# A change to a kernel

A Trainium2 kernel in raw Bass. Each change is traced through the code before it is run; then its result is given, and at the end why.

## The inputs

From the reference program:

~~~python
D_MODEL = 1024
BATCH = 1
SEQ = 128
DEPTH = 1
DEC_BATCH = 1
DEC_SEQ = 1024
PAST_LEN = 256
GRID_W = 64
W_A = 256
W_B = 256
W_C = 512
HEAD_C = 64
H_C = W_C // HEAD_C
D_MIX = W_A + W_B + W_C
CONV_A = 3
CONV_B = 31
LORA_W = 64
LORA_A = 64
N_DIR = 2
OFF_B = 4 * W_A
OFF_C = OFF_B + 3 * W_B
SHIFT_W = 3 * W_C + N_DIR * LORA_W + N_DIR * LORA_A
OFF_G = OFF_C + SHIFT_W
D_IN = OFF_G + W_C
RMS_EPS = 1e-6
LN_EPS = 1e-5
GN_EPS = 64e-5
kernel_name = "hybrid_conv_rwkv7_flow_step"
_drawn_inputs = setup_inputs
def setup_inputs(seed: int = 0) -> dict:
    key = jax.random.key(seed)
    ks = jax.random.split(key, 32)
    nrm = lambda i, shape, s: jax.random.normal(ks[i], shape, jnp.float32) * s
    L = DEPTH
    return {
        'x_prompt': nrm(0, (BATCH, SEQ, D_MODEL), 1.0),
        'x_sample': nrm(1, (DEC_BATCH, DEC_SEQ, D_MODEL), 1.0),
        'c': nrm(2, (DEC_BATCH, D_MODEL), 1.0),
        'state_rwkv': nrm(3, (DEC_BATCH, DEPTH, N_DIR, H_C, HEAD_C, HEAD_C), 0.3),
        'c_ctx': nrm(4, (D_MODEL,), 1.0),
        'ada_w': nrm(5, (L, D_MODEL, 3 * D_MODEL), 0.5 * D_MODEL ** -0.5),
        'ada_b': nrm(6, (L, 3 * D_MODEL), 0.02),
        'g_pre': 1.0 + nrm(7, (L, D_MODEL), 0.05),
        'g_post': 1.0 + nrm(8, (L, D_MODEL), 0.05),
        'w_in': nrm(9, (L, D_MODEL, D_IN), D_MODEL ** -0.5),
        'conv_a': nrm(10, (L, CONV_A, W_A), CONV_A ** -0.5),
        'conv_b': nrm(11, (L, CONV_B, W_B), CONV_B ** -0.5),
        'conv_b_bias': nrm(12, (L, W_B), 0.02),
        'ln_b_g': 1.0 + nrm(13, (L, W_B), 0.05),
        'ln_b_b': nrm(14, (L, W_B), 0.02),
        'mu': jax.random.uniform(ks[15], (L, SHIFT_W), jnp.float32, 0.1, 0.9),
        'w0': jax.random.uniform(ks[16], (L, N_DIR, W_C), jnp.float32, -4.0, 1.0),
        'w2': nrm(17, (L, N_DIR, LORA_W, W_C), 0.1 * LORA_W ** -0.5),
        'a0': nrm(18, (L, N_DIR, W_C), 0.5),
        'a2': nrm(19, (L, N_DIR, LORA_A, W_C), 0.1 * LORA_A ** -0.5),
        'k_k': 0.85 + nrm(20, (L, W_C), 0.05),
        'k_a': 1.0 + nrm(21, (L, W_C), 0.05),
        'r_k': nrm(22, (L, H_C, HEAD_C), 0.1),
        'gn_g': 1.0 + nrm(23, (L, W_C), 0.05),
        'gn_b': nrm(24, (L, W_C), 0.02),
        'w_out': nrm(25, (L, D_MIX, D_MODEL), D_MIX ** -0.5),
    }
def setup_inputs(seed=0):
    import zlib
    import numpy as np
    out = dict(_drawn_inputs(seed))
    spreads = {}
    factors = {'state_rwkv': 7.734,
     'g_post': 3.986,
     'conv_b_bias': 8.0,
     'ln_b_g': 8.0,
     'ln_b_b': 49.869,
     'w2': 4.072,
     'gn_g': 5.306,
     'gn_b': 24.182}
    for name, (base, spread) in spreads.items():
        noise = np.random.default_rng([zlib.crc32(name.encode()), seed]).standard_normal(out[name].shape)
        drawn = base * np.exp(spread * noise) if base else spread * noise
        out[name] = __import__('jax').numpy.asarray(drawn.astype(out[name].dtype))
    for name, factor in factors.items():
        out[name] = (out[name] * factor).astype(out[name].dtype)
    return out
~~~

## The kernel

This version passes the check below. Parts that the changes do not touch are left out, as marked.

~~~python
from contextlib import ExitStack
import concourse.bass as bass
from concourse import mybir
ALU = mybir.AluOpType
ACT = mybir.ActivationFunctionType
F32 = mybir.dt.float32
F32R = mybir.dt.float32r
P = 128
D_MODEL = 1024
KT = D_MODEL // P
SEQ, DEC_SEQ = 128, 1024
GRID_W = 64
ROWS = DEC_SEQ // GRID_W
TP, TS = 2, 132
W = TS + DEC_SEQ + 2
NB = 3
NC = W // NB
D_MIX = 1024
CONV_A, CONV_B = 3, 31
HEAD = 64
C = 64
PAIRS = 4
LEVELS = 6
E_HALF = 0.6065306597126334
RMS_EPS, LN_EPS, GN_EPS, KK_EPS = 1e-6, 1e-5, 64e-5, 1e-12
VEC_ROWS = {}
# ... lines 27 to 36 stand in the diff
          ("mix", 7), ("mix", 8), ("mix", 9), ("mix", 10), ("mix", 11), ("mix", 12), ("mix", 13)]
TILES = [kind for kind, _ in PIECES for _ in range(2)]
MIX0 = TILES.index("mix")
MIXES = TILES.count("mix")
RING = 3
PIECE = 2048
N_ADA = KT
GATE_AFTER = 1
GATES = KT // 2
LOADS = []
for _n in range(len(PIECES)):
    LOADS.append(("z", _n))
# ... lines 49 to 58 stand in the diff
    return LOADS.index((kind, k)) // RING
def evicted(by, i):
    return 2 * EVICT_BY[:i + 1].count(by)
def hybrid_step_kernel(nc, x_prompt, x_sample, c, state_rwkv, c_ctx, ada_w, ada_b, g_pre, g_post, w_in,
                       conv_a, conv_b, conv_b_bias, ln_b_g, ln_b_b, mu, w0, w2, a0, a2, k_k, k_a,
                       r_k, gn_g, gn_b, w_out, y_prompt, y_sample, new_state):
    ctx = ExitStack()
    with ctx:
# ... lines 67 to 79 left out
        ps = ctx.enter_context(nc.psum_tensor("ps", [P, 8, 512], F32))
# ... lines 81 to 88 left out
        vT, kT, rT, kkT = (zc[:, 4 * n:4 * n + 4, :] for n in range(4))
# ... lines 90 to 95 left out
        vec = sb("vec", N_VEC)
        cb = sb("cb", N_CB)
# ... lines 98 to 101 left out
        shf = sb("shf", KT, 2)
        scl = sb("scl", KT, 2)
        small = sb("small", 36)
        epst = sb("epst", 4)
        lvl = sb("lvl", LEVELS, C)
        eye = sb("eye", P)
# ... lines 108 to 112 left out
        tri = sb("tri", 2, 3, C)
        w2s = sb("w2s", 512)
        a2s = sb("a2s", 512)
        def carve(start=0):
            at = [start]
            def take(*shape):
# ... lines 119 to 125 left out
                    return v
                names = "abcd"[:len(shape)]
                return v.rearrange(f"p ({' '.join(names)}) -> p {' '.join(names)}",
# ... lines 129 to 135 stand in the diff
        state_in = state_rwkv[0, 0].rearrange("d (a g) v k -> d g v a k", g=2)
        take = carve()
        ring = take(RING, PIECE)
        rounds = take(2, PIECE)
        lo2 = take(4, W)
        raw = take(2, W)
        nsum = take(W)
        ones = take(P)
        back = take(4, P)
        kn = take(W)
        w_rest = rounded("weights_rest", arena_at, RING, PIECE)
        w_round = rounded("weights_rounded", arena_at + 4 * RING * PIECE, 2, PIECE)
        lo2_r = rounded("input_rest_2", arena_at + 4 * (RING + 2) * PIECE, 4, W)
        kk_r = rounded("input_rest_1", zc_at + 4 * 12 * W, 4, W)
        hi_of_h = rounded("input_rounded", hT_at, KT, W)
        lo_full = [kkT[:, k, :] if k < 4 else lo2[:, k - 4, :] for k in range(KT)]
        lo_of_h = [kk_r[:, k, :] if k < 4 else lo2_r[:, k - 4, :] for k in range(KT)]
        T = zc[:, 0:8, :]
        xa, ya = rT, zc[:, 16:18, :]
# ... lines 155 to 161 stand in the diff
        grow, gpost = zc[:, 16, 0:256], zc[:, 17, 0:256]
        blocks = raw[:, 1, 0:7 * P].rearrange("p (l j) -> p l j", l=7)
        triw = nsum[:, 0:4 * P].rearrange("p (l j) -> p l j", l=4)
        ss, rs = small[:, 0:9], small[:, 9:18]
        part1 = ExitStack()
        def sem1(name):
            s = part1.enter_context(nc.semaphore(name))
            sems1.append(s.num)
            return s
        sems1 = []
        s_vec = sem1("vectors_landed")
        s_w2 = sem1("lora_landed")
        s_x = [sem1(f"x_landed_{g}") for g in range(len(GROUPS))]
        s_adab = sem1("ada_b_landed")
        s_wl = [sem1(f"weights_landed_{i}") for i in range(RING)]
        s_al = [sem1(f"ada_landed_{k}") for k in range(KT)]
        s_wu = sem1("weights_used")
        s_wh = sem1("weights_rounded")
        s_wo1 = sem1("weights_rest_ready")
        s_hf = sem1("hT_copied_full")
        s_hfa = sem1("hT_last_block_full")
        s_hs = sem1("hT_rest_ready")
# ... lines 184 to 186 left out
        s_const = sem1("constants_built")
# ... lines 188 to 191 left out
        s_pclear = sem1("row_banks_cleared")
        s_ct = sem1("modulation_transposed")
        s_vt = sem1("vectors_transposed")
        s_vc = sem1("vectors_copied")
# ... lines 196 to 204 stand in the diff
        s_xc = [sem1("xT_copied_by_act"), sem1("xT_copied_by_dve")]
        s_ha = sem1("hT_rounded")
        s_z = sem1("tile_projected")
# ... lines 208 to 235 left out
        s_sb = sem1("yb_spilled")
        s_sg = sem1("gate_c_spilled")
        def xT_half(i, half):
# ... lines 239 to 247 stand in the diff
            return ps[:, NB * (j % 2):NB * (j % 2) + NB, 0:NC]
        def as3(a):
            return a.rearrange("p (n w) -> p n w", n=NB)
        def read_by(j):
            i = j - TILES.index(TILES[j])
            if TILES[j] == "u2":
                i += TILES.count("gc")
            return {"u2": s_th, "u1": s_glu, "gb": s_gb, "xa": s_xa, "cg": s_cx, "bg": s_bg, "ga": s_ya,
                    "mix": s_raw, "gc": s_gc}[TILES[j]], i + 1
        with nc.Block() as block:
            @block.sync
            def _(sp):
                def flat(a):
# ... lines 261 to 274 stand in the diff
                    sp.dma_start(va[r0:r0 + n, :], flat(given[name]).rearrange("(r p) -> r p", p=P)).then_inc(s_c, 16)
# ... lines 276 to 297 stand in the diff
                    sp.wait_ge(ready, count)
                    sp.dma_start(mix_dram[first:first + 2].rearrange("m p w -> p m w"), tiles).then_inc(spilled, 16)
                for n, (kind, k) in enumerate(LOADS):
                    if n >= RING:
                        before, m = LOADS[n - RING]
                        used, per = {"gate": (s_gu, 1), "z": (s_z, 2)}[before]
                        sp.wait_ge(used, per * (m + 1))
                    elif n:
                        sp.wait_ge(s_wu, 6 + n)
# ... lines 307 to 328 left out
            def _(pool):
                n_pool = [0]
                def link(ins):
# ... lines 332 to 341 stand in the diff
                    link(pool.affine_select(out=m, in_=m, compare_op=ALU.is_ge, fill=0.0, base=0,
                                            pattern=[[-b, P // b], [0, b]], channel_multiplier=1))
                    link(pool.affine_select(out=m, in_=m, compare_op=ALU.is_ge, fill=0.0, base=b - 1,
# ... lines 345 to 350 stand in the diff
                    link(pool.tensor_copy(eyes[r, :], blocks[r, 0, r]))
                    link(pool.tensor_tensor(lvl[r, :, :], blocks[r, 1:7, r], blocks[r, 0:6, r], ALU.subtract))
                pool.memset(ones[:, :], 1.0 / 256)
                link(pool.memset(triw, 1.0))
# ... lines 355 to 387 stand in the diff
                    m = j - MIX0
                    if m >= 0:
                        if m:
                            pool.wait_ge(s_mix, m)
                        pool.wait_ge(s_raw, m + 1)
                        pool.tensor_tensor(nsum[:, 1:W - 1], raw[:, m % 2, 0:W - 2], raw[:, m % 2, 2:W], ALU.add).then_inc(s_sum, 1)
            @block.scalar
            def _(act):
                act.wait_ge(s_vc, 1)
# ... lines 397 to 404 stand in the diff
                        act.activation(xT_half(i, half), xbank(i, half).rearrange("p (k t) -> p k t", k=4),
                                       ACT.Copy).then_inc(s_xc[0], 1)
                for g, tiles in enumerate(GROUPS):
                    act.wait_ge(s_x[g], 16)
                    for i in tiles:
# ... lines 410 to 439 stand in the diff
                    if a:
                        act.wait_ge(s_ks, NB * a)
                    act.activation(zc[:, 17, :], kT[:, a, :], ACT.Square, scale=col("k_k", a)).then_inc(s_kq, 1)
                    r = slice(32 * a, 32 * a + 32)
                    for n in range(NB):
                        act.wait_ge(s_ks, NB * a + n + 1)
                        act.activation(kn[r, n * NC:(n + 1) * NC], ps[r, 6 + n % 2, 0:NC], ACT.Sqrt,
                                       bias=epst[r, 2:3]).then_inc(s_kd, 1)
                def layer_norm():
                    for n in range(NB):
# ... lines 450 to 453 left out
                        act.activation(kn[:, cut], ps[:, 7, 0:NC], ACT.Sqrt, bias=epst[:, 1:2]).then_inc(s_ls, 1)
                    for g in range(2):
                        act.wait_ge(s_lr, g + 1)
                        act.activation(T[:, 2 + g, :], T[:, g, :], ACT.Tanh, scale=0.5).then_inc(s_lt, 1)
                round_weights(1)
                for j, kind in enumerate(TILES):
                    h, z = j % 2, zbanks(j)
                    i = j - TILES.index(kind)
                    if kind in ("u2", "gb", "ga", "gc", "xa", "mix"):
                        act.wait_ge(s_z, j + 1)
                    if kind == "u2":
                        act.activation(as3(T[:, h, :]), z, ACT.Tanh, scale=0.5).then_inc(s_th, 1)
# ... lines 466 to 469 left out
                    elif kind == "xa":
                        act.activation(as3(xa[:, h, :]), z, ACT.Copy).then_inc(s_xa, 1)
                    elif kind == "ga":
                        act.activation(as3(xa[:, 2 + h, :]), z, ACT.Tanh, scale=0.5).then_inc(s_th, 1)
                    elif kind == "mix":
# ... lines 475 to 483 left out
                        act.activation(as3(raw[:, i % 2, :]), z, ACT.Copy).then_inc(s_raw, 1)
                    elif kind == "gc":
                        act.activation(as3(T[:, 4 + i, :]), z, ACT.Tanh, scale=0.5).then_inc(s_th, 1)
# ... lines 487 to 493 left out
                        act.wait_ge(s_mix, 13)
                        act.activation(lwT, lwT, ACT.Tanh).then_inc(s_lwt, 1)
            @block.tensor
# ... lines 497 to 503 stand in the diff
                    pe.wait_ge(s_xn, i + 1)
                    if i >= X_SLOTS:
                        pe.wait_ge(s_xc[EVICT_BY[i - X_SLOTS]], evicted(EVICT_BY[i - X_SLOTS], i - X_SLOTS))
                    for half in range(2):
                        for m in range(4):
                            k = 4 * half + m
# ... lines 510 to 536 stand in the diff
                        cut = slice(n * NC, (n + 1) * NC)
                        if n == 0:
# ... lines 539 to 541 left out
                        pe.matmul(ps[:, 6, 0:NC], ones[:, :], T[:, 4, cut], start=True, stop=False)
                        pe.matmul(ps[:, 6, 0:NC], ones[:, :], T[:, 5, cut], start=False, stop=True).then_inc(s_lm, 1)
                    if step > 0:
# ... lines 545 to 549 left out
                        pe.matmul(ps[:, 7, 0:NC], ones[:, :], T[:, 2, cut], start=True, stop=False)
                        pe.matmul(ps[:, 7, 0:NC], ones[:, :], T[:, 3, cut], start=False, stop=True).then_inc(s_lv, 1)
                def kk_norm(a):
                    pe.wait_ge(s_kq, a + 1)
                    for n in range(NB):
                        if n == 2:
                            pe.wait_ge(s_kd, NB * a + 1)
                        elif a:
# ... lines 558 to 584 stand in the diff
                        kk_norm(j - MIX0 - 6)
                    if b < NB - 1:
                        continue
# ... lines 588 to 595 stand in the diff
                                last = pe.matmul(ps[32 * b:32 * b + 2, 6, 0:256], mods[:, k, :], ring[:, slot_of("gate", g), at:at + 256],
                                                 start=(k == 0), stop=(k == KT - 1))
                        last.then_inc(s_gu, 1)
                pe.wait_ge(s_kr, 1)
                for a in range(PAIRS):
                    for n in range(NB):
                        at = NB * a + n
                        if at >= 2:
                            pe.wait_ge(s_kn, at - 1)
                        pe.matmul(ps[:, 6 + at % 2, 0:NC], back[:, a, :], kn[:, n * NC:(n + 1) * NC],
                                  start=True, stop=True).then_inc(s_kp, 1)
            @block.vector
            def _(dve):
                n_dve = [0]
                def link(ins):
                    n_dve[0] += 1
# ... lines 612 to 624 stand in the diff
                        dve.tensor_copy(xT_half(i, half), xbank(i, half).rearrange("p (k t) -> p k t", k=4)).then_inc(s_xc[1], 1)
                def normalise(g):
                    a, b = GROUPS[g][0], GROUPS[g][-1] + 1
                    dve.wait_ge(s_sd, g + 1)
# ... lines 629 to 686 stand in the diff
                taps_done = [0]
                def conv_some(n):
# ... lines 689 to 695 left out
                def conv_taps(g, first, last):
                    x, o = T[:, 2 + g, :], T[:, 4 + g, :]
                    order = [CONV_B // 2] + [t for t in range(CONV_B) if t != CONV_B // 2]
                    for t in order[first:last]:
# ... lines 700 to 704 left out
                        for at, n, step in ((TP, SEQ, 1), (TS, ROWS, GRID_W)):
                            lo, hi = max(0, -off), min(n, n - off)
# ... lines 707 to 715 left out
                def conv_a_half(g):
# ... lines 717 to 719 left out
                    for t, off in ((0, -1), (2, 1)):
# ... lines 721 to 723 left out
                        lo, hi = max(0, -off), GRID_W - max(0, off)
                        link(dve.scalar_tensor_tensor(out=og[:, :, lo:hi], in0=xg[:, :, lo + off:hi + off], scalar=w,
                                                      in1=og[:, :, lo:hi], op0=ALU.mult, op1=ALU.add))
                def layer_norm():
# ... lines 728 to 744 left out
                    for g in range(2):
                        dve.tensor_scalar(T[:, g, :], T[:, g, :], col("ln_b_g", g), col("ln_b_b", g),
                                          ALU.mult, ALU.add).then_inc(s_lr, 1)
# ... lines 748 to 753 left out
                def kk_ready():
                    for at in range(NB * PAIRS):
                        a, cut = at // NB, slice(at % NB * NC, at % NB * NC + NC)
                        dve.wait_ge(s_kp, at + 1)
                        dve.scalar_tensor_tensor(out=kkT[:, a, cut], in0=kT[:, a, cut], scalar=col("k_k", a),
                                                 in1=ps[:, 6 + at % 2, 0:NC], op0=ALU.mult, op1=ALU.mult).then_inc(s_kn, 1)
                for j, kind in enumerate(TILES):
                    h, z = j % 2, zbanks(j)
# ... lines 762 to 767 stand in the diff
                        dve.wait_ge(s_z, j + 1)
                    if kind == "u1":
                        dve.wait_ge(s_th, 5 + h)
                        dve.scalar_tensor_tensor(out=as3(T[:, 2 + h, :]), in0=as3(T[:, h, :]), scalar=1.0, in1=z,
                                                 op0=ALU.add, op1=ALU.mult).then_inc(s_glu, 1)
                    elif kind == "gb":
                        dve.wait_ge(s_th, 7 + h)
                        dve.scalar_tensor_tensor(out=as3(T[:, 6 + h, :]), in0=as3(T[:, 6 + h, :]), scalar=1.0, in1=z,
                                                 op0=ALU.add, op1=ALU.mult).then_inc(s_gb, 1)
# ... lines 777 to 868 left out
        lo, hi = slice(0, 64), slice(64, 128)
# ... lines 870 to 890 left out
        S = [take(2, PAIRS, C) for _ in range(2)]
# ... lines 892 to 916 left out
        with nc.Block() as block:
# ... lines 918 to 1104 left out
            def _(act):
# ... lines 1106 to 1114 left out
                def key_factor(n):
# ... lines 1116 to 1118 left out
                    for a in range(PAIRS):
                        act.activation(kd[:, :, a, :], av[:, :, a, :], ACT.Identity, bias=oka[:, a:a + 1],
                                       scale=hka[:, a:a + 1]).then_inc(q_f, 1)
# ... lines 1122 to 1340 left out
                def transpose_x(n, l):
                    dve.wait_ge(q_Q, 5 * n + l)
                    dve.transpose(X[n % 2], bank(1)).then_inc(q_X, 1)
# ... lines 1344 to 1405 left out
        XO = 3
# ... lines 1407 to 1413 left out
        back = take(4, P)
# ... lines 1415 to 1470 left out
        def rest_of_w_out(e, c):
            part = wo_part(c)
# ... lines 1473 to 1560 left out
                def products(i, k0, whole, rests, at):
                    for k in range(k0, k0 + 4):
                        if i == 0 and k % 2 == 0:
                            by = REST_OF_WO_BY[k // 2]
                            pe.wait_ge(f_wr[by], REST_OF_WO_BY[:k // 2 + 1].count(by))
                        hi, rest = (v[:, k % 4, at:at + P] for v in (whole, rests))
                        for b in range(2):
                            o, cut = ps[:, 2 * (i % 2) + b, :], slice(512 * b, 512 * b + 512)
                            pe.matmul(o, hi, wo_hi[:, k, cut], start=(k == 0), stop=False)
                            pe.matmul(o, hi, wo_lo[:, k, cut], start=False, stop=False)
                            last = pe.matmul(o, rest, wo_hi[:, k, cut], start=False, stop=(k == 7))
                    return last
# ... lines 1573 to 1594 left out
                def deviation(b):
                    act.wait_ge(f_pv, 4 * b + 4)
                    if b:
                        act.wait_ge(f_pr, 4 * b)
                    n = width(CUTS[b])
                    act.activation(sd[:, 0:n], ps[:, 6, 0:n], ACT.Sqrt, bias=epst[:, 3:4], scale=1.0 / HEAD).then_inc(f_sd, 1)
# ... lines 1601 to 1622 left out
                def round_inputs(b):
                    cut = BLOCKS[4 * b][1]
                    for n in range(4 * b, 4 * b + 4):
                        act.wait_ge(f_yc, n + 1)
                        act.activation(y_hi[:, n % 4, cut], y[:, n % 4, cut], ACT.Copy).then_inc(f_yh, 1)
                    if b:
                        act.wait_ge(f_bo, 4 * b + 4)
                        act.activation(yab_hi[:, :, cut], yab[:, :, cut], ACT.Copy).then_inc(f_ah, 1)
# ... lines 1631 to 1689 left out
                def normalise(n):
                    a, cut = BLOCKS[n]
                    dve.wait_ge(f_pr, n + 1)
                    dve.tensor_tensor(y[:, a, cut], y[:, a, cut], ps[:, (7, 4)[a % 2], 0:width(cut)], ALU.mult).then_inc(f_n, 1)
# ... lines 1694 to 1715 left out
                def rest(n):
                    a, cut = BLOCKS[n]
                    dve.wait_ge(f_yh, n + 1)
                    dve.tensor_tensor(y_lo[:, a, cut], y[:, a, cut], y_hi[:, a, cut].bitcast(F32), ALU.subtract).then_inc(f_yl, 1)
# ... lines 1720 to 1767 left out
~~~

## The check

Each version is built for the chip and then run in the instruction-level simulator with its race detector on. The run must end, and the outputs must be finite and agree with the reference within bounds. A version can fail by a data race, a semaphore race, a deadlock, NaN or inf, wrong values, a read of memory that it has not written, or a refusal by the build. The simulator fills memory that was never written with NaN and refuses most reads of bytes that still belong to an earlier tile.

## Change 1, to the kernel above

~~~diff
--- before.py
+++ after.py
@@ -27,10 +27,12 @@
 _n = 0
 for _name, _rows in (("c_ctx", 8), ("c", 8), ("g_pre", 8), ("conv_b_bias", 2), ("ln_b_g", 2), ("ln_b_b", 2),
                      ("mu", 14), ("w0", 8), ("a0", 8), ("k_k", 4), ("k_a", 4), ("r_k", 4), ("gn_g", 4),
-                     ("gn_b", 4), ("conv_a", 6)):
+                     ("gn_b", 4), ("conv_a", 6),
+                     ("b_shift", 8), ("b_scale", 8)):
     VEC_ROWS[_name] = (_n, _rows)
     _n += _rows
-N_VEC = _n
+N_ROWS = _n
+N_VEC = VEC_ROWS["b_shift"][0]
 N_CB = 2 * CONV_B
 N_C = VEC_ROWS["c_ctx"][1] + VEC_ROWS["c"][1]
 PIECES = [("gc", 14), ("gc", 15), ("u2", 5), ("u1", 4), ("gb", 6), ("xa", 0), ("cg", 2), ("bg", 1), ("ga", 3),
@@ -49,10 +51,10 @@
     if 0 <= _n - GATE_AFTER < GATES:
         LOADS.append(("gate", _n - GATE_AFTER))
 GROUPS = ((0,), (1, 2), (3, 4), (5, 6), (7, 8))
-H_CUTS = [(n, k) for n in range(NB) for k in range(KT)]
-EVICT_BY = [1, 1, 1, 1, 1, 0, 0, 0, 0]
+EVICT_BY = [1, 1, 1, 1, 0, 1, 0, 0, 0]
 X_SLOTS = 3
 BY_ACT = 2
+TOGETHER = KT - 2
 def slot_of(kind, k):
     return LOADS.index((kind, k)) % RING
 def turn_of(kind, k):
@@ -129,7 +131,9 @@
                                    **{names[i]: shape[i] for i in range(len(shape))})
             return take
         def cols(name):
-            return vec[:, VEC_ROWS[name][0]:VEC_ROWS[name][0] + VEC_ROWS[name][1]]
+            r0, n = VEC_ROWS[name]
+            at = r0 if r0 < N_VEC else r0 - N_VEC
+            return vec[:, at:at + n]
         def col(name, i):
             return cols(name)[:, i:i + 1]
         DIRS = range(2)
@@ -155,7 +159,8 @@
         va, vb = raw[:, 0, 0:P], raw[:, 0, P:2 * P]
         junk = kn[:, 16:16 + D_MODEL]
         spare = rT.rearrange("p a w -> p (a w)")
-        row, adab = spare[:, 0:512], spare[:, 512:1024]
+        row = spare[:, 0:512]
+        select = small[:, 34:36]
         hflat = hT[:, :, :].rearrange("p k w -> p (k w)")
         ada_at = [hflat[:, PIECE * k:PIECE * (k + 1)] for k in range(4)] + \
                  [spare[:, 1024:1024 + PIECE], rounds[:, 1, :], ring[:, 1, :], ring[:, 2, :]]
@@ -196,9 +201,9 @@
         s_tm = sem1("tanh_of_modulation")
         s_smod = sem1("silu_of_modulation")
         s_row = sem1("ada_rows_copied")
-        s_at = sem1("ada_transposed")
+        s_at = sem1("ada_turned")
+        s_sc = sem1("scale_and_shift_ready")
         s_ss = sem1("squares_summed")
-        s_ms = sem1("mean_square_ready")
         s_sd = sem1("x_deviation_ready")
         s_xn = sem1("x_normalised")
         s_xt = sem1("x_transposed")
@@ -239,9 +244,10 @@
             at = TP if i == 0 else TS + P * (i - 1)
             return (kkT, lo2)[half][:, 0:4, at:at + P]
         def xbank(i, half):
-            return ps[:, 1 + 2 * (i % X_SLOTS) + half, :]
-        def inside(n):
-            return max(TP, NC * n), min(W - 2, NC * (n + 1))
+            return ps[:, 2 * (i % X_SLOTS) + half, :]
+        BY_DVE_END = NC * BY_ACT
+        def turned(k):
+            return ps[:, 7, 256 + 4 * k:260 + 4 * k]
         def dest(m):
             return zc[:, m + 8 if m < 4 else m if m < 8 else m - 8 if m < 12 else m + 4, :]
         def zbanks(j):
@@ -261,14 +267,18 @@
                     names = "abcd"[:len(a.shape)]
                     return a if len(names) == 1 else a.rearrange(f"{' '.join(names)} -> ({' '.join(names)})")
                 def load_ada(k):
-                    sp.dma_start(ada_at[k], ada_w[0, k * P:(k + 1) * P, 0:2048]).then_inc(s_al[k], 16)
+                    for s in range(2):
+                        at = D_MODEL * s + P * k
+                        sp.dma_start(ada_at[k].rearrange("p (m s n) -> p s m n", m=KT, s=2)[:, s],
+                                     ada_w[0, :, at:at + P].rearrange("(m p) n -> p m n", p=P)).then_inc(s_al[k], 16)
                 def load_z(p):
                     at = 256 * PIECES[p][1]
                     sp.dma_start(ring[:, slot_of("z", p), :].rearrange("p (k n) -> p k n", k=KT),
                                  w_in[0, :, at:at + 256].rearrange("(k p) n -> p k n", p=P)).then_inc(s_wl[slot_of("z", p)], 16)
                 given = {"c_ctx": c_ctx, "c": c, "g_pre": g_pre, "conv_b_bias": conv_b_bias, "ln_b_g": ln_b_g,
                          "ln_b_b": ln_b_b, "mu": mu, "w0": w0, "a0": a0, "k_k": k_k, "k_a": k_a, "r_k": r_k,
-                         "gn_g": gn_g, "gn_b": gn_b, "conv_a": conv_a}
+                         "gn_g": gn_g, "gn_b": gn_b, "conv_a": conv_a, "b_shift": ada_b[:, 0:D_MODEL],
+                         "b_scale": ada_b[:, D_MODEL:2 * D_MODEL]}
                 xs = x_sample[0].rearrange("(i p) d -> p i d", p=P)
                 for name in ("c_ctx", "c"):
                     r0, n = VEC_ROWS[name]
@@ -276,22 +286,17 @@
                 sp.dma_start(xtok[:, 0, :], x_prompt[0]).then_inc(s_x[0], 16)
                 for g, tiles in enumerate(GROUPS[1:]):
                     sp.dma_start(xtok[:, tiles[0]:tiles[-1] + 1, :], xs[:, tiles[0] - 1:tiles[-1], :]).then_inc(s_x[g + 1], 16)
-                load_ada(0)
-                load_ada(1)
                 for name, (r0, n) in VEC_ROWS.items():
                     if name not in ("c_ctx", "c"):
                         sp.dma_start(va[r0:r0 + n, :], flat(given[name]).rearrange("(r p) -> r p", p=P)).then_inc(s_vec, 16)
                 sp.dma_start(vb[0:N_CB, :], conv_b.rearrange("a j (h p) -> (a j h) p", p=P)).then_inc(s_vec, 16)
+                load_z(0)
+                for k in range(KT):
+                    load_ada(k)
                 sp.wait_ge(s_clear, 1)
                 for s in range(2):
-                    sp.dma_start(adab[s:P:32, :], ada_b[:, 0:2048].rearrange("o (b n) -> (o b) n", n=512)).then_inc(s_adab, 16)
                     sp.dma_start(grow[s:P:32, :], ada_b[:, 2048:3072].rearrange("o (b n) -> (o b) n", n=256)).then_inc(s_adab, 16)
                     sp.dma_start(gpost[s:P:32, :], g_post.rearrange("o (b n) -> (o b) n", n=256)).then_inc(s_adab, 16)
-                for k in range(2, 6):
-                    load_ada(k)
-                load_z(0)
-                load_ada(6)
-                load_ada(7)
                 sp.dma_start(w2s[:, :], w2.rearrange("a n r d -> (a n r) d")).then_inc(s_w2, 16)
                 sp.dma_start(a2s[:, :], a2.rearrange("a n r d -> (a n r) d")).then_inc(s_w2, 16)
                 def spill(first, tiles, ready, count, spilled):
@@ -332,10 +337,20 @@
                     n_pool[0] += 1
                     ins.then_inc(s_pool, 1)
                     pool.wait_ge(s_pool, n_pool[0])
-                pool.memset(adab, 0.0)
                 pool.memset(grow, 0.0)
                 pool.memset(gpost, 0.0).then_inc(s_clear, 1)
                 link(pool.memset(blocks, 1.0))
+                def early():
+                    for n, e in enumerate((RMS_EPS, LN_EPS, KK_EPS, GN_EPS)):
+                        pool.memset(epst[:, n:n + 1], e)
+                    link(pool.memset(select, 0.0))
+                    for b in range(4):
+                        link(pool.affine_select(out=select, in_=select, compare_op=ALU.not_equal, fill=1.0, base=-32 * b,
+                                                pattern=[[-1, 2]], channel_multiplier=1))
+                    for v in (kkT, lo2):
+                        for a in (0, TS - 2, W - 2):
+                            last = pool.memset(v[:, 0:4, a:a + 2], 0.0)
+                    last.then_inc(s_const, 1)
                 for l in range(7):
                     b = 1 << l
                     m = blocks[:, l, :].rearrange("p (n b) -> p n b", b=b)
@@ -345,6 +360,7 @@
                                             pattern=[[b, P // b], [0, b]], channel_multiplier=-1))
                     if l == 0:
                         pool.tensor_copy(eye[:, :], blocks[:, 0, :]).then_inc(s_const, 1)
+                        early()
                 link(pool.tensor_copy(heads[:, :], blocks[:, 6, :]))
                 for half in range(2):
                     r = slice(64 * half, 64 * half + 64)
@@ -355,33 +371,20 @@
                 for n, (sign, base) in enumerate(((1, -1), (1, 0), (-1, -1), (-1, 0))):
                     link(pool.affine_select(out=triw[:, n, :], in_=triw[:, n, :], compare_op=ALU.is_ge, fill=0.0,
                                             base=base, pattern=[[sign, P]], channel_multiplier=-sign))
-                for d in range(2):
-                    for half in range(2):
-                        r = slice(64 * half, 64 * half + 64)
-                        for slot, kind in enumerate((0, 1, 0)):
-                            link(pool.tensor_copy(tri[r, d, slot, :], triw[r, 2 * d + kind, r]))
-                for n, e in enumerate((RMS_EPS, LN_EPS, KK_EPS, GN_EPS)):
-                    pool.memset(epst[:, n:n + 1], e)
-                link(pool.memset(back, 0.0))
-                link(pool.affine_select(out=back, in_=back, compare_op=ALU.not_equal, fill=1.0, base=0,
-                                        pattern=[[-32, 4], [-16, 2], [0, HEAD]], channel_multiplier=1))
-                link(pool.memset(kn[:, 0:16], 0.0))
-                for v in (kkT, lo2):
-                    pool.memset(v[:, 0:4, TS - 2:TS], 0.0)
-                for a in (0, W - 2):
-                    for v in (kk_r, lo2_r):
-                        last = pool.tensor_copy(v[:, :, a:a + 2], kn[:, 0:8].rearrange("p (k c) -> p k c", c=2))
-                last.then_inc(s_const, 1)
-                pool.wait_ge(s_wu, 4)
-                for a in (0, W - 2):
-                    last = pool.tensor_copy(hi_of_h[:, :, a:a + 2], kn[:, 0:16].rearrange("p (k c) -> p k c", c=2))
-                last.then_inc(s_const, 1)
                 def split_rest(p):
                     at = slot_of("z", p)
                     pool.wait_ge(s_wh, p + 1)
                     pool.tensor_tensor(w_rest[:, at, :], ring[:, at, :], w_round[:, p % 2, :].bitcast(F32),
                                        ALU.subtract).then_inc(s_wo1, 1)
                 split_rest(0)
+                for d in range(2):
+                    for half in range(2):
+                        r = slice(64 * half, 64 * half + 64)
+                        for slot, kind in enumerate((0, 1, 0)):
+                            link(pool.tensor_copy(tri[r, d, slot, :], triw[r, 2 * d + kind, r]))
+                link(pool.memset(back, 0.0))
+                pool.affine_select(out=back, in_=back, compare_op=ALU.not_equal, fill=1.0, base=0,
+                                   pattern=[[-32, 4], [-16, 2], [0, HEAD]], channel_multiplier=1).then_inc(s_const, 1)
                 for j in range(len(TILES)):
                     if j % 2 == 0 and j // 2 + 1 < len(PIECES):
                         split_rest(j // 2 + 1)
@@ -397,8 +400,10 @@
                 act.activation(small[:, 18:34], vec[:, 0:16], ACT.Tanh, scale=0.5).then_inc(s_tm, 1)
                 def deviation(g):
                     a, b = GROUPS[g][0], GROUPS[g][-1] + 1
-                    act.wait_ge(s_ms, g + 1)
-                    act.activation(ss[:, a:b], ss[:, a:b], ACT.Sqrt).then_inc(s_sd, 1)
+                    act.wait_ge(s_ss, b)
+                    if g == 0:
+                        act.wait_ge(s_const, 2)
+                    act.activation(ss[:, a:b], ss[:, a:b], ACT.Sqrt, bias=epst[:, 0:1], scale=1.0 / D_MODEL).then_inc(s_sd, 1)
                 def evict(i):
                     for half in range(2):
                         act.wait_ge(s_xt, 2 * i + half + 1)
@@ -410,30 +415,38 @@
                         if i:
                             act.wait_ge(s_ss, i)
                         act.activation(junk, xtok[:, i, :], ACT.Square, accum_out=ss[:, i:i + 1]).then_inc(s_ss, 1)
-                    if g != 1:
-                        deviation(max(g - 1, 0))
-                deviation(len(GROUPS) - 1)
-                for i in range(9):
-                    if EVICT_BY[i] == 0:
-                        evict(i)
+                    deviation(g)
                 def round_weights(p):
                     act.wait_ge(s_wl[slot_of("z", p)], 16 * (turn_of("z", p) + 1))
                     if p >= 2:
                         act.wait_ge(s_z, 2 * (p - 1))
                     act.activation(w_round[:, p % 2, :], ring[:, slot_of("z", p), :], ACT.Copy).then_inc(s_wh, 1)
-                act.wait_ge(s_const, 2)
+                def copy_rows(k):
+                    act.wait_ge(s_wu, k + 1)
+                    if k >= 2:
+                        act.wait_ge(s_at, k - 1)
+                    half = slice(256 * (k % 2), 256 * (k % 2) + 256)
+                    act.activation(row[:, half], ps[:, 6, half], ACT.Copy).then_inc(s_row, 1)
+                def round_inputs(k):
+                    act.wait_ge(s_hf, k + 1)
+                    act.activation(hi_of_h[:, k, 0:BY_DVE_END], lo_full[k][:, 0:BY_DVE_END], ACT.Copy).then_inc(s_ha, 1)
+                    if k == 0:
+                        act.wait_ge(s_xc[0], evicted(0, 8))
+                    act.activation(lo_full[k][:, BY_DVE_END:W - 2], lo_full[k][:, BY_DVE_END:W - 2], ACT.Identity,
+                                   bias=shf[:, k, 1:2], scale=scl[:, k, 1:2]).then_inc(s_hfa, 1)
+                    act.wait_ge(s_hfa, k + 1)
+                    act.activation(hi_of_h[:, k, BY_DVE_END:W], lo_full[k][:, BY_DVE_END:W], ACT.Copy).then_inc(s_ha, 1)
+                evict(4)
                 round_weights(0)
-                for at, (n, k) in enumerate(H_CUTS):
-                    lo, hi = inside(n)
-                    if n < BY_ACT:
-                        act.wait_ge(s_hf, at + 1)
-                    else:
-                        act.wait_ge(s_hfa, k + 1)
-                    act.activation(hi_of_h[:, k, lo:hi], lo_full[k][:, lo:hi], ACT.Copy).then_inc(s_ha, 1)
-                    if n == BY_ACT - 1:
-                        lo, hi = inside(BY_ACT)
-                        act.activation(lo_full[k][:, lo:hi], lo_full[k][:, lo:hi], ACT.Identity,
-                                       bias=shf[:, k, 1:2], scale=scl[:, k, 1:2]).then_inc(s_hfa, 1)
+                copy_rows(0)
+                evict(6)
+                copy_rows(1)
+                evict(7)
+                evict(8)
+                for k in range(KT):
+                    round_inputs(k)
+                    if k + 2 < KT:
+                        copy_rows(k + 2)
                 def kk_norm(a):
                     act.wait_ge(s_mix, 5 + a)
                     act.wait_ge(s_sa, 16)
@@ -497,7 +510,7 @@
             def _(pe):
                 pe.wait_ge(s_const, 1)
                 pe.wait_ge(s_c, 32)
-                pe.transpose(ps[:, 5, 0:N_C], va[0:N_C, :], eye[0:N_C, 0:N_C]).then_inc(s_ct, 1)
+                pe.transpose(ps[:, 7, 320:320 + N_C], va[0:N_C, :], eye[0:N_C, 0:N_C]).then_inc(s_ct, 1)
                 pe.wait_ge(s_smod, 1)
                 mods = smod[:, :].rearrange("p (s k) -> p k s", k=KT)
                 def transpose_x(i):
@@ -510,27 +523,40 @@
                             last = pe.transpose(xbank(i, half)[:, P * m:P * m + P], xtok[:, i, P * k:P * k + P], eye[:, :])
                         last.then_inc(s_xt, 1)
                 def modulate(k):
-                    pe.wait_ge(s_al[k], 16)
-                    for b in range(4):
-                        last = pe.matmul(ps[32 * b:32 * b + 2, 0, :], mods[:, k, :], ada_at[k][:, 512 * b:512 * b + 512],
-                                         start=(k == 0), stop=(k == KT - 1))
+                    pe.wait_ge(s_al[k], 32)
+                    if k:
+                        pe.wait_ge(s_row, k)
+                    half = slice(256 * (k % 2), 256 * (k % 2) + 256)
+                    for m in range(KT):
+                        b = 32 * (m % 4)
+                        last = pe.matmul(ps[b:b + 2, 6, half], mods[:, m, :], ada_at[k][:, 256 * m:256 * m + 256],
+                                         start=(m < 4), stop=(m >= 4))
                     last.then_inc(s_wu, 1)
-                for i in range(4):
+                def turn(k):
+                    pe.wait_ge(s_row, k + 1)
+                    if k:
+                        pe.wait_ge(s_sc, k)
+                    else:
+                        pe.wait_ge(s_vc, 3)
+                    for s in range(2):
+                        at = 256 * (k % 2) + P * s
+                        last = pe.matmul(turned(k)[:, 2 * s:2 * s + 2], row[:, at:at + P], select, start=True, stop=True)
+                    last.then_inc(s_at, 1)
+                for i in range(5):
+                    transpose_x(i)
+                pe.wait_ge(s_vec, 16 * (len(VEC_ROWS) - 1))
+                pe.transpose(ps[:, 7, 0:N_ROWS], va[0:N_ROWS, :], eye[0:N_ROWS, 0:N_ROWS]).then_inc(s_vt, 1)
+                pe.transpose(ps[:, 7, P:P + N_CB], vb[0:N_CB, :], eye[0:N_CB, 0:N_CB]).then_inc(s_vt, 1)
+                for i in range(5, 7):
                     transpose_x(i)
                 pe.wait_ge(s_pclear, 1)
-                for k in range(5):
-                    transpose_x(k + 4)
-                    modulate(k)
-                pe.wait_ge(s_vec, 16 * (len(VEC_ROWS) - 1))
-                pe.transpose(ps[:, 7, 0:N_VEC], va[0:N_VEC, :], eye[0:N_VEC, 0:N_VEC]).then_inc(s_vt, 1)
-                pe.transpose(ps[:, 7, P:P + N_CB], vb[0:N_CB, :], eye[0:N_CB, 0:N_CB]).then_inc(s_vt, 1)
-                for k in range(5, KT):
-                    modulate(k)
-                pe.wait_ge(s_row, 1)
-                pe.wait_ge(s_xc[EVICT_BY[6]], evicted(EVICT_BY[6], 6))
-                for m in range(4):
-                    last = pe.transpose(ps[:, 1, P * m:P * m + P], row[:, P * m:P * m + P], eye[:, :])
-                last.then_inc(s_at, 1)
+                pe.wait_ge(s_const, 2)
+                modulate(0)
+                transpose_x(7)
+                turn(0)
+                modulate(1)
+                transpose_x(8)
+                turn(1)
                 def layer_norm(step):
                     if step < NB:
                         n = step
@@ -558,27 +584,50 @@
                             pe.wait_ge(s_kd, NB * a)
                         pe.matmul(ps[32 * a:32 * a + 32, 6 + n % 2, 0:NC], heads[:, 48:80], zc[:, 17, n * NC:(n + 1) * NC],
                                   start=True, stop=True).then_inc(s_ks, 1)
-                pe.wait_ge(s_const, 3)
-                pe.wait_ge(s_w2, 32)
-                for j, b in [(j, b) for b in range(NB) for j in range(2)] + [(j, b) for j in range(2, len(TILES)) for b in range(NB)]:
+                def products(j, b, ks):
                     p = j // 2
                     cut = slice(P * (j % 2), P * (j % 2) + P)
                     w_hi = w_round[:, p % 2, :].rearrange("p (k n) -> p k n", k=KT)
                     w_lo = w_rest[:, slot_of("z", p), :].rearrange("p (k n) -> p k n", k=KT)
+                    o, cols_b = ps[:, NB * (j % 2) + b, 0:NC], slice(NC * b, NC * (b + 1))
+                    for k in ks:
+                        pe.matmul(o, w_hi[:, k, cut], hi_of_h[:, k, cols_b], start=(k == 0), stop=False)
+                        pe.matmul(o, w_hi[:, k, cut], lo_of_h[k][:, cols_b], start=False, stop=False)
+                        last = pe.matmul(o, w_lo[:, k, cut], hi_of_h[:, k, cols_b], start=False, stop=(k == KT - 1))
+                    return last
+                pe.wait_ge(s_xc[0], evicted(0, 8))
+                pe.wait_ge(s_xc[1], evicted(1, 8))
+                pe.wait_ge(s_wh, 1)
+                pe.wait_ge(s_wo1, 1)
+                for k in range(TOGETHER):
+                    modulate(k + 2)
+                    pe.wait_ge(s_hs, 2 * k + 1)
+                    for b in range(BY_ACT):
+                        for j in range(2):
+                            products(j, b, [k])
+                    turn(k + 2)
+                    pe.wait_ge(s_hs, 2 * k + 2)
+                    for j in range(2):
+                        products(j, BY_ACT, [k])
+                for j in range(2):
+                    for k in range(TOGETHER, KT):
+                        pe.wait_ge(s_hs, 2 * k + 2)
+                        for b in range(NB):
+                            last = products(j, b, [k])
+                    last.then_inc(s_z, 1)
+                pe.wait_ge(s_const, 3)
+                pe.wait_ge(s_w2, 32)
+                for j, b in [(1, NB - 1)] + [(j, b) for j in range(2, len(TILES)) for b in range(NB)]:
+                    p = j // 2
                     if j % 2 == 0 and b == 0:
                         pe.wait_ge(s_wh, p + 1)
                         pe.wait_ge(s_wo1, p + 1)
                     if j >= 2 and b == 0:
                         pe.wait_ge(*read_by(j - 2))
-                    o, cols_b = ps[:, NB * (j % 2) + b, 0:NC], slice(NC * b, NC * (b + 1))
-                    for k in range(KT):
-                        if j == 0:
-                            pe.wait_ge(s_hs, KT * b + k + 1)
-                        pe.matmul(o, w_hi[:, k, cut], hi_of_h[:, k, cols_b], start=(k == 0), stop=False)
-                        pe.matmul(o, w_hi[:, k, cut], lo_of_h[k][:, cols_b], start=False, stop=False)
-                        last = pe.matmul(o, w_lo[:, k, cut], hi_of_h[:, k, cols_b], start=False, stop=(k == KT - 1))
-                    if b == NB - 1:
-                        last.then_inc(s_z, 1)
+                    if j >= 2:
+                        last = products(j, b, range(KT))
+                        if b == NB - 1:
+                            last.then_inc(s_z, 1)
                     if j == MIX0 + 1 or (j == MIX0 + 2 and b == 0):
                         layer_norm(NB * (j - MIX0 - 1) + b)
                     if MIX0 + 6 <= j <= MIX0 + 9 and b == 0:
@@ -588,8 +637,6 @@
                     g = p - GATE_AFTER
                     if j % 2 and 0 <= g < GATES:
                         pe.wait_ge(s_wl[slot_of("gate", g)], 16 * (turn_of("gate", g) + 1))
-                        if g == 0:
-                            pe.wait_ge(s_pclear, 2)
                         for k in (2 * g, 2 * g + 1):
                             for b in range(4):
                                 at = D_MODEL * (k % 2) + 256 * b
@@ -612,13 +659,13 @@
                     ins.then_inc(s_dve, 1)
                     dve.wait_ge(s_dve, n_dve[0])
                 dve.wait_ge(s_ct, 1)
-                dve.tensor_copy(vec[:, 0:N_C], ps[:, 5, 0:N_C]).then_inc(s_vc, 1)
+                dve.tensor_copy(vec[:, 0:N_C], ps[:, 7, 320:320 + N_C]).then_inc(s_vc, 1)
                 dve.wait_ge(s_vc, 1)
                 dve.wait_ge(s_tm, 1)
                 link(dve.scalar_tensor_tensor(out=smod[:, :], in0=small[:, 18:34], scalar=1.0, in1=vec[:, 0:16],
                                               op0=ALU.add, op1=ALU.mult))
                 dve.tensor_scalar(smod[:, :], smod[:, :], 0.5, None, ALU.mult).then_inc(s_smod, 1)
-                dve.memset(ps[:, 0, :], 0.0).then_inc(s_pclear, 1)
+                dve.memset(ps[:, 6, :], 0.0).then_inc(s_pclear, 1)
                 def evict(i):
                     for half in range(2):
                         dve.wait_ge(s_xt, 2 * i + half + 1)
@@ -629,58 +676,51 @@
                     link(dve.reciprocal(rs[:, a:b], ss[:, a:b]))
                     for i in GROUPS[g]:
                         dve.tensor_scalar(xtok[:, i, :], xtok[:, i, :], rs[:, i:i + 1], None, ALU.mult).then_inc(s_xn, 1)
-                for g, tiles in enumerate(GROUPS):
-                    a, b = tiles[0], tiles[-1] + 1
-                    dve.wait_ge(s_ss, b)
-                    dve.tensor_scalar(ss[:, a:b], ss[:, a:b], 1.0 / D_MODEL, RMS_EPS, ALU.mult, ALU.add).then_inc(s_ms, 1)
-                    if g != 1:
-                        normalise(max(g - 1, 0))
-                    if g >= 2:
-                        for i in GROUPS[g - 2]:
-                            evict(i)
-                normalise(len(GROUPS) - 1)
+                normalise(0)
+                normalise(1)
+                evict(0)
+                normalise(2)
+                evict(1)
+                evict(2)
+                normalise(3)
+                evict(3)
+                normalise(4)
+                evict(5)
                 dve.wait_ge(s_vt, 2)
+                dve.tensor_copy(vec[:, 0:N_C], ps[:, 7, N_VEC:N_ROWS])
                 dve.tensor_copy(vec[:, N_C:], ps[:, 7, N_C:N_VEC]).then_inc(s_vc, 1)
-                dve.tensor_scalar(cb[:, :], ps[:, 7, P:P + N_CB], 0.5, None, ALU.mult)
-                dve.wait_ge(s_vc, 2)
+                dve.tensor_scalar(cb[:, :], ps[:, 7, P:P + N_CB], 0.5, None, ALU.mult).then_inc(s_vc, 1)
+                dve.wait_ge(s_vc, 3)
                 dve.tensor_scalar(cah[:, :], cols("conv_a"), 0.5, None, ALU.mult)
                 dve.tensor_scalar(hmu[:, :], cols("mu"), 0.5, None, ALU.mult)
                 dve.tensor_scalar(hka[:, :], cols("k_a"), 0.5, None, ALU.mult)
                 dve.tensor_scalar(oka[:, :], cols("k_a"), -0.5, 1.0, ALU.mult, ALU.add)
                 dve.tensor_scalar(omu[:, :], cols("mu"), -1.0, 1.0, ALU.mult, ALU.add)
-                dve.wait_ge(s_wu, KT)
-                dve.wait_ge(s_adab, 96)
-                dve.tensor_tensor(row, ps[:, 0, :], adab, ALU.add).then_inc(s_row, 1)
-                dve.wait_ge(s_xc[0], evicted(0, 8))
-                dve.memset(ps[:, 6, 0:256], 0.0).then_inc(s_pclear, 1)
-                dve.wait_ge(s_at, 1)
-                rows4 = ps[:, 1, :].rearrange("p (m b r) -> p b m r", m=4, b=4)
-                dve.tensor_copy(shf[:, :, :].rearrange("p (b m) s -> p b m s", b=2), rows4[:, 0:2, :, 0:2])
-                for b in range(2):
-                    scaled = dve.scalar_tensor_tensor(out=scl[:, 4 * b:4 * b + 4, :], in0=rows4[:, 2 + b, :, 0:2], scalar=1.0,
-                                                      in1=cols("g_pre")[:, 4 * b:4 * b + 4].unsqueeze(2).to_broadcast([P, 4, 2]),
-                                                      op0=ALU.add, op1=ALU.mult)
-                link(scaled)
-                def full(at):
-                    n, k = H_CUTS[at]
-                    lo, hi = inside(n)
-                    if n == 0:
-                        dve.tensor_scalar(lo_full[k][:, TP:TP + SEQ], lo_full[k][:, TP:TP + SEQ], scl[:, k, 0:1],
-                                          shf[:, k, 0:1], ALU.mult, ALU.add)
-                        lo = TS
-                    dve.tensor_scalar(lo_full[k][:, lo:hi], lo_full[k][:, lo:hi], scl[:, k, 1:2], shf[:, k, 1:2],
-                                      ALU.mult, ALU.add).then_inc(s_hf, 1)
-                def rest(at):
-                    n, k = H_CUTS[at]
-                    lo, hi = inside(n)
-                    dve.wait_ge(s_ha, at + 1)
-                    dve.tensor_tensor(lo_of_h[k][:, lo:hi], lo_full[k][:, lo:hi], hi_of_h[:, k, lo:hi].bitcast(F32),
-                                      ALU.subtract).then_inc(s_hs, 1)
-                for at in range(len(H_CUTS) + 2):
-                    if at < KT * BY_ACT:
-                        full(at)
-                    if at >= 2:
-                        rest(at - 2)
+                def scale_and_shift(k):
+                    dve.wait_ge(s_at, k + 1)
+                    dve.tensor_scalar(shf[:, k, :], turned(k)[:, 0:2], col("b_shift", k), None, ALU.add)
+                    dve.tensor_scalar(scl[:, k, :], turned(k)[:, 2:4], col("b_scale", k), col("g_pre", k),
+                                      ALU.add, ALU.mult).then_inc(s_sc, 1)
+                def full(k):
+                    dve.wait_ge(s_sc, k + 1)
+                    dve.tensor_scalar(lo_full[k][:, TP:TP + SEQ], lo_full[k][:, TP:TP + SEQ], scl[:, k, 0:1],
+                                      shf[:, k, 0:1], ALU.mult, ALU.add)
+                    dve.tensor_scalar(lo_full[k][:, TS:BY_DVE_END], lo_full[k][:, TS:BY_DVE_END], scl[:, k, 1:2],
+                                      shf[:, k, 1:2], ALU.mult, ALU.add).then_inc(s_hf, 1)
+                def rest(k):
+                    for part, cut in enumerate((slice(0, BY_DVE_END), slice(BY_DVE_END, W))):
+                        dve.wait_ge(s_ha, 2 * k + part + 1)
+                        dve.tensor_tensor(lo_of_h[k][:, cut], lo_full[k][:, cut], hi_of_h[:, k, cut].bitcast(F32),
+                                          ALU.subtract).then_inc(s_hs, 1)
+                link(dve.tensor_scalar(cols("b_scale"), cols("b_scale"), 1.0, None, ALU.add))
+                dve.wait_ge(s_xc[0], evicted(0, 4))
+                dve.wait_ge(s_xc[1], evicted(1, 5))
+                for k in range(KT + 1):
+                    if k < KT:
+                        scale_and_shift(k)
+                        full(k)
+                    if k:
+                        rest(k - 1)
                 U1 = TILES.index("u1")
                 taps_after = dict(zip(range(U1, MIX0), (8, 8, 8, 8, 7, 7, 3, 3, 4, 3, 2, 1)))
                 assert sum(taps_after.values()) == 2 * CONV_B
@@ -762,6 +802,7 @@
                     i = j - TILES.index(kind)
                     if j == 2 * (GATE_AFTER + GATES):
                         dve.wait_ge(s_gu, GATES)
+                        dve.wait_ge(s_adab, 64)
                         link(dve.tensor_tensor(grow, ps[:, 6, 0:256], grow, ALU.add))
                         dve.tensor_tensor(grow, grow, gpost, ALU.mult).then_inc(s_gr, 1)
                     if kind in ("u1", "gb", "cg", "bg", "ga", "gc"):
~~~

### Trace

1. Hunks in order.
 - VEC_ROWS gains b_shift and b_scale; N_ROWS is split from N_VEC; EVICT_BY changes; TOGETHER=6.
 - cols() remaps the new rows. adab goes; select=small[:,34:36].
 - Semaphore s_sc arrives and s_ms goes. xbank moves to banks 0-5; turned(k) lies in bank 7.
 - SP: ada_w loads go by column block, 2 DMAs each, and the bias rows join va.
 - Pool: early() holds epst, select and pads; split_rest(0) moves up.
 - ACT: deviation takes bias and scale; copy_rows and round_inputs are new.
 - PE: modulate, turn and products interleave. The gate no longer waits for s_pclear 2.
 - DVE: new evict order, scale_and_shift, full, rest; s_adab becomes 64.

2. Rows. 8+8+8+2+2+2+14+8+8+4+4+4+4+4+6=86, so N_VEC=86 and N_ROWS=102, within 128 partitions. b_shift has r0=86, giving column 0; b_scale has 94, giving column 8. `tensor_copy(vec[:, 0:N_C], ps[:, 7, N_VEC:N_ROWS])` moves 16 columns there. Does it destroy c before use? tanh reads vec[:,0:16], and DVE waits `s_tm, 1`; the smod product is linked. Closed. s_vec: 15 names plus conv_b = 16 DMAs, and len(VEC_ROWS)-1=16.

3. Loads. ada_at[k] viewed as (m s n) receives rows m*128+p, columns 1024s+128k. The matmul for m reads columns 256m..256m+256, which is [s,n] of row block m against mods[:,m,:]. Two DMAs make 32, matching `s_al[k], 32`. All ada loads now precede s_clear. Targets hT, rT[1024:3072], rounds 1 and ring 1,2 touch neither grow nor gpost, the regions being cleared.

4. modulate accumulates in bank 6: m<4 starts quadrant m, and m+4 adds in the same quadrant. Does the start destroy the other half? By the Trainium skill's PSUM page first_mm clears bits over bank and quadrant, not data; each other-half group is already finished. Bank conflict of ACT copy against PE? modulate(k) waits `s_row, k`, while copy_rows(k) waits `s_wu, k + 1`: strict alternation. Rows outside b:b+2 come from `dve.memset(ps[:, 6, :], 0.0)` behind s_pclear, so the 128-partition read is defined.

5. select is 1 where p-32b-c=0, for c 0,1. row.T @ select sums the four quadrants' two rows, others zero. turned(k)[:,0:2] is shift, 2:4 is scale. PE waits `s_const, 2`, raised after select's links. select at 34:36 lies past small 18:34 and inside 36; a hidden user of those columns would be in lines not printed.

6. Bank 7: ct at 320:336, vt at 0:102 and 128:190, turned at 256:288, all disjoint. DVE reads ct before smod, which PE awaits. turn(0) waits `s_vc, 3`; DVE's increments are c copy 1, vec copy 2, cb 3. The unsignalled copy stands earlier on DVE's strict FIFO queue. turn(k) waits `s_sc, k`, after DVE's reads of turned(k-1).

7. Start-up order. EVICT_BY=[1,1,1,1,0,1,0,0,0].
 - transpose_x(3) needs normalise(2), which follows evict(0), which needs x0. x5 needs normalise(3) after evict(2). x6 needs evict(3), which DVE does before normalise(4).
 - x7 needs ACT evict(4), s_xc[0]=2. ACT does that right after squares, before copy_rows(0).
 - DVE evict(5) needs x5, issued after the vt transposes, whose only wait is on DMAs. x8 needs s_xc[1]=10.
 - ACT copy_rows(1) needs modulate(1), which follows turn(0), needing s_row 1 and s_vc 3. Then evict(7), evict(8). No cycle.

8. Main loop, k=0: modulate(2) has s_row 2. s_hs 1 needs rest(0), run by DVE in trip 1 after scale_and_shift(1), which needs turn(1), issued before the loop. rest(0) needs s_ha 1 from round_inputs(0), which needs s_hf 1. turn(2) needs s_row 3: copy_rows(2) follows round_inputs(0), with s_wu 3 and s_at 1 met. Trip k=3: modulate(5) has s_row 5; s_hs 7 needs turn(4), issued in trip 2; turn(5) needs copy_rows(5), after round_inputs(3). Last trip 5: modulate(7), turn(7), then k=6,7 wait s_hs 14 and 16, which DVE trips 7 and 8 give. No deadlock.

9. Does hi_of_h overwrite ada data still needed? hi_of_h[k] covers 1158k..1158k+1158. k=0 is written after s_wu 2. k=1 ends at 2316 in ada_at[1], after s_wu 3. k=3 ends at 4632 in ada_at[2], after copy_rows(4), s_wu 5. k=5 reaches 6948 in ada_at[3], after s_wu 7. Row halves: copy_rows(k) waits `s_at, k - 1`, hence turn(k-2). ring 1 and 2 reload at s_wu 7 and 8. rounds[1] is rewritten after z1 landed, later still.

10. Columns. NC=386, BY_DVE_END=772=132+5*128, so DVE's part needs tiles 0-5: waits `evicted(0, 4)`=2 and `evicted(1, 5)`=10. ACT's part is tiles 6-8, s_xc[0]=8. Pads 0:2, 130:132, 1156:1158 are memset in kkT and lo2; ACT has waited s_const 2. hi copies cover 0:772 and 772:1158, and the rest subtraction covers the same, so every matmul operand passes through a rounded view. full touches 2:130 and 132:772; the pads stay 0.

11. RAW on one engine: full waits s_sc; ACT's second copy waits s_hfa; b_scale+1 is linked. deviation computes sqrt(ss/1024+eps) after s_ss b, with epst ready by s_const 2. (turned+(1+b))*g matches the old formula.

12. products write banks 0-5 after `s_xc` 8 and 10, so no evict read remains. Each (j,b) owns a bank, start at k==0, stop at k==7. s_z rises once per tile; the loop then resumes at (1,2), which does no product.

13. Gate: bank 6 columns 0:256 keep zero rows from the first memset, and modulate writes only the same row pairs. turn(7) waited s_row 8, so ACT has left the bank. s_adab: 2*2*16=64, correct. Pool's s_const 3 comes after split_rest(0), which needs only s_wh 1; PE waits for it after tile 1.

14. The riskiest access is ACT writing hi_of_h over live ada blocks, closed by `act.wait_ge(s_wu, k + 1)` in copy_rows ahead of each round_inputs. Next is bank 6 sharing, closed by s_row. No fault was found; the forecast is a pass, with residual doubt only over unprinted lines.

Verdict before the run: it passes the check (chance of passing: 84 in 100).

### Result

The version passed the check. It also gave the right result on a Trainium2 chip.

## Why change 1 passed

A near version failed with a data race:

~~~text
PsumBankConflict: PSUM bank conflict (core 0): PE WRITE(ps) and the earlier DVE READ(ps) both use PSUM bank 7, partitions 0-31, and nothing orders them: the earlier instruction is DVE instruction #31 and engine PE is only synchronized with DVE instructions through #25.
Prior Instruction I-3393 : DVE TensorScalarPtr out=[dt.float32@cb_set:[[62, 128], [1, 62]]] in=[dt.float32@ps_set+3712:[[4096, 128], [1, 62]], 0.5] op0=AluOpType.mult reverse0=False op1=AluOpType.bypass reverse1=False apply_transpose=False is_tensor_scalar_addr=False is_scalar_tensor_tensor=False is_tensor_tensor_scan=False negate_second_output=False 
[cut]
~~~

From that version to this one:

~~~diff
--- before.py
+++ after.py
@@ -525,6 +525,6 @@
                 def modulate(k):
                     pe.wait_ge(s_al[k], 32)
-                    if k >= 2:
-                        pe.wait_ge(s_row, k - 1)
+                    if k:
+                        pe.wait_ge(s_row, k)
                     half = slice(256 * (k % 2), 256 * (k % 2) + 256)
                     for m in range(KT):
@@ -535,4 +535,8 @@
                 def turn(k):
                     pe.wait_ge(s_row, k + 1)
+                    if k:
+                        pe.wait_ge(s_sc, k)
+                    else:
+                        pe.wait_ge(s_vc, 3)
                     for s in range(2):
                         at = 256 * (k % 2) + P * s
@@ -686,6 +690,6 @@
                 dve.tensor_copy(vec[:, 0:N_C], ps[:, 7, N_VEC:N_ROWS])
                 dve.tensor_copy(vec[:, N_C:], ps[:, 7, N_C:N_VEC]).then_inc(s_vc, 1)
-                dve.tensor_scalar(cb[:, :], ps[:, 7, P:P + N_CB], 0.5, None, ALU.mult)
-                dve.wait_ge(s_vc, 2)
+                dve.tensor_scalar(cb[:, :], ps[:, 7, P:P + N_CB], 0.5, None, ALU.mult).then_inc(s_vc, 1)
+                dve.wait_ge(s_vc, 3)
                 dve.tensor_scalar(cah[:, :], cols("conv_a"), 0.5, None, ALU.mult)
                 dve.tensor_scalar(hmu[:, :], cols("mu"), 0.5, None, ALU.mult)
~~~

Bank 7 is the place most easily broken. It holds the turned vectors that DVE still reads and, right after, the output of `turn(0)`. The columns differ (128 to 189 for the `cb` read, 256 to 259 for the turn), but the checker, like the Trainium skill's PSUM page, counts by bank and quadrant. Disjoint columns therefore do not help.

In `turn`, `pe.wait_ge(s_vc, 3)` holds the first write. The third increment now sits on the last of these reads, `dve.tensor_scalar(cb[:, :], ps[:, 7, P:P + N_CB], ...)`. Later turns wait `pe.wait_ge(s_sc, k)`, raised after DVE has read `turned(k-1)`.

The near version had neither wait, and its `cb` instruction carried no increment. Its message names a DVE read at `ps_set+3712`, 62 columns wide. That is 7*512+128, the `cb` read. The PE instruction is cut off, but the counts place it. DVE instruction #31 is the `cb` read. #25 is the normalisation of tile 7, which `transpose_x(7)` waits for, while `transpose_x(8)` would wait for #26. The only PE write to bank 7 between those two is in `turn(0)`. The rule comes from the message and agrees with the PSUM page. Whether the unguarded `turn(1)` would also be reported was not run. The diff also tightens the wait in `modulate`, which concerns bank 6 and not this message.

The trace in hindsight. The forecast was right. Step 6 decided it: it places the bank 7 regions, counts the three `s_vc` increments and ties `turn(0)` to the third and `turn(k)` to `s_sc`. Recounted: 86 and 102 rows, `s_xc` values 2, 10 and 8, `s_hs` 1, 7, 14 and 16, `s_adab` 64, and the `hi_of_h` ends 2316, 4632 and 6948 all hold. 

Step 5 leaves uses of small[:,34:36] in unprinted lines open, and step 3 rests partly on a layout whose lines are left out; the pass settles both for the checker, and the right result on a chip agrees for the run made there.

To carry over. When new PE writes go to a PSUM bank and quadrant from which VectorE still reads other columns, check that PE waits, itself or through another engine, for an increment on the last such read or on a later VectorE compute instruction or drain, then do the same for each repeated write.
